# A change to a kernel

A Trainium2 kernel in raw Bass. Each change is traced through the code before it is run; then its result is given, and at the end why.

## The inputs

From the reference program:

~~~python
D_MODEL = 1024
BATCH = 1
SEQ = 256
DEPTH = 2
MEM_LEN = 256
HEAD_DIM = 64
EPS = 1e-6
A_WIDTH = D_MODEL // 2
A_HEADS = A_WIDTH // HEAD_DIM
MOBA_BLOCK = 256
MOBA_TOPK = 3
MOBA_QCHUNK = 64
B_HEADS = 4
B_VW = D_MODEL // 4
B_DV = B_VW // B_HEADS
B_DK = B_DV // 2
B_KW = B_HEADS * B_DK
GATE_RANK = 16
GATE_TEMP = 16.0
GLA_CHUNK = 64
M_WIDTH = D_MODEL // 4
M_HEADS = 4
M_DH = M_WIDTH // M_HEADS
IN_SPLITS = (A_WIDTH, A_WIDTH, A_WIDTH, A_WIDTH,
             B_KW, B_KW, B_VW, B_VW, GATE_RANK,
             M_WIDTH, M_WIDTH)
IN_PROJ = sum(IN_SPLITS)
DEPTH_2 = 1
HG_HEADS = 8
HG_KDIM = 128
HG_VDIM = 128
HG_CHUNK = 64
HG_WIDTH_K = HG_HEADS * HG_KDIM
HG_WIDTH_V = HG_HEADS * HG_VDIM
MLA_HEADS = 8
MLA_Q_RANK = 384
MLA_KV_RANK = 256
MLA_NOPE = 128
MLA_ROPE = 64
MLA_VDIM = 128
MLA_QK_DIM = MLA_NOPE + MLA_ROPE
ROPE_THETA = 10000.0
Q_BLOCK = 128
N_BRANCH = 2
IN_COLS = sum(IN_SPLITS_2)
N_GROUPS = 8
EXPERTS_PER_GROUP = 8
TOP_K_IN_GROUP = 2
EXPERT_FF = 512
def setup_inputs(seed=0):
    out = dict(first_inputs(seed))
    for name, value in second_inputs(seed + 1).items():
        if name != "x":
            out[name + "_2"] = value
    return out
def setup_inputs(seed=0):
    import zlib
    import numpy as np
    out = dict(_drawn_inputs(seed))
    spreads = {}
    factors = {'g_pre': 4.266,
     'g_q_moba': 3.509,
     'g_k_moba': 7.122,
     'g_gla_out': 5.162,
     'g_mem': 8.0,
     'g_q_mem': 8.0,
     'g_k_mem': 7.326,
     'attn_norm_w_2': 3.013,
     'hg_out_norm_w_2': 21.8,
     'mla_q_norm_w_2': 8.0,
     'mla_kv_norm_w_2': 8.0,
     'router_group_b_2': 32.232,
     'router_expert_b_2': 46.352,
     'final_norm_w_2': 8.084,
     'hg_lower_bound_2': 4.0,
     'ffn_norm_w_2': 8.0,
     'router_group_w_2': 4.666,
     'router_expert_w_2': 4.92,
     'expert_w1_2': 4.604,
     'expert_w3_2': 4.298,
     'expert_w2_2': 4.328}
    for name, (base, spread) in spreads.items():
        noise = np.random.default_rng([zlib.crc32(name.encode()), seed]).standard_normal(out[name].shape)
        drawn = base * np.exp(spread * noise) if base else spread * noise
        out[name] = __import__('jax').numpy.asarray(drawn.astype(out[name].dtype))
    for name, factor in factors.items():
        out[name] = (out[name] * factor).astype(out[name].dtype)
    return out
~~~

## The kernel

This version passes the check below. Parts that the changes do not touch are left out, as marked.

~~~python
from collections import deque
from contextlib import ExitStack, nullcontext
import concourse.bass as bass
from concourse import mybir
F32 = mybir.dt.float32
I32 = mybir.dt.int32
F32R = mybir.dt.float32r
ALU = mybir.AluOpType
ACTF = mybir.ActivationFunctionType
AXX = mybir.AxisListType.X
D = 1024
NE = 64
# ... lines 13 to 25 left out
for _n, _w in [("ident", 128), ("U", 512), ("UX", 256), ("MB", 128), ("Dm", 384), ("CM", 384), ("Lt", 128),
# ... lines 27 to 68 left out
    def at(self, *name):
        return (None, 0) if self.dry else self.value[name]
# ... lines 71 to 77 left out
    def wait_ge(self, sem, value):
        if sem is not None and self.met.get(sem.name, 0) < value:
            self.met[sem.name] = value
            self.e.wait_ge(sem, value)
# ... lines 82 to 93 left out
class Plan:
    def __init__(self):
        self.steps, self.pool, self.filled, self.turns = [], deque(range(8)), [0] * 8, {}
# ... lines 97 to 99 left out
    def get(self):
        b = self.pool.popleft()
        self.filled[b] += 1
        return b, self.filled[b]
    def put(self, *banks):
        self.pool.extend(b for b, _ in banks)
# ... lines 106 to 143 left out
def order_of_work(uses):
# ... lines 145 to 223 left out
        B = get()
# ... lines 225 to 227 left out
    def step(*what, banks=(), buffers=()):
        def one():
            add(*what)
            put(*banks)
# ... lines 232 to 248 left out
        through = set()
# ... lines 250 to 353 left out
    def layer(l):
# ... lines 355 to 423 left out
        def outs():
# ... lines 425 to 430 left out
            for h, k in [(h, k) for ks in BY_TURN for h in range(2) for k in ks]:
# ... lines 432 to 435 left out
                if k == 3:
                    add("residual", l, h, bs[h])
# ... lines 438 to 457 left out
        B = get()
# ... lines 459 to 617 left out
        live, before = [], None
# ... lines 619 to 675 left out
    def ends():
# ... lines 677 to 689 left out
        add("residual", 2, 0, bs)
# ... lines 691 to 705 left out
        add("residual", 2, 1, bs)
        A, B = get(), get()
# ... lines 708 to 717 left out
def program(nc, A, out, cap=CAP):
    with ExitStack() as ctx:
        def sem(n):
            return ctx.enter_context(nc.semaphore(n))
# ... lines 722 to 731 left out
        banks = [ctx.enter_context(nc.psum_tensor(f"ps{i}", [128, 512], F32)) for i in range(8)]
        def ps(B):
            return banks[B[0]]
# ... lines 735 to 743 left out
        xk = oG
# ... lines 745 to 846 left out
        ident = c("ident")
# ... lines 848 to 855 left out
        pe_moe, pe_x = sem("pe_moe"), sem("pe_x")
# ... lines 857 to 861 left out
        dve_route, dve_moe = sem("dve_route"), sem("dve_moe")
        fp_x, fv_x, fp_up, fp_turn, fp_down, fa_silu, fa_norm, fv_hid, fv_turned, fv_sum, fv_norm, fv_out, f_out = (
            sem(n) for n in ("fp_x", "fv_x", "fp_up", "fp_turn", "fp_down", "fa_silu", "fa_norm", "fv_hid", "fv_turned", "fv_sum", "fv_norm",
                             "fv_out", "f_out"))
        uses = streams(A)
        plan = order_of_work(uses)
        book = Book()
        mark, at, ever = book.mark, book.at, book.ever
        NU = len(uses)
        def slot_of(u):
            s = 6 if u == NU - 1 else u % 2
            return slots[s][:, 0:uses[u][2] * uses[u][3]].rearrange("p (k n) -> p k n", k=uses[u][2])
        def columns(u, k, half):
            plane = slot_of(u)[:, k, :]
            if uses[u][0] == "fold":
                return in_runs(plane, 8)[:, :, 4 * half:4 * half + 4]
            return plane if half is None else plane[:, 512 * half:512 * half + 512]
        def landed(u, k=0):
            if u == 0:
                return s_first[k // 4], 16
            if u == NU - 1:
                return s_w[6], 16
            return s_w[u % 2], 16 * ((u + 1) // 2)
        RING = [7, 8, 1 - NU % 2, 4, NU % 2, 6, 2, 3, 5]
        NR = len(RING)
        EARLY = [len(range(2, NU - 1, 2)), len(range(1, NU - 1, 2)), 0, 0, 0, 0, 1, 0, 0]
        def expert_slot(m):
            k = 8 if m % 3 < 2 else 4
            return slots[RING[m % NR]].rearrange("p (k n) -> p k n", k=k)
        def expert_landed(m):
            s = RING[m % NR]
            return s_w[s], 16 * (EARLY[s] + m // NR + 1)
        def operand(lhs, k):
            if lhs[0] == "o":
                hi, lo = os_[k // 4]
                return hi[:, k % 4, :], lo[:, k % 4, :], ("T", lhs, k // 2 * 2)
            hi, lo = {"h": hr, "om": hr, "m": mTr, "oa": oar, "y": oar}[lhs[0]]
            return hi[:, k, :], lo[:, k, :], ("T", {"h": lhs[-1], "m": "mem"}.get(lhs[0], lhs[0]), k // 2 * 2)
        def turned(n, k2):
            pair = slice(k2, k2 + 2)
            if n in (0, 1, 2):
                return x, p(("gpre0", "gpre1", "gattn")[n])[:, pair], hr[0][:, pair, :], hr[1][:, pair, :]
            if n == "mem":
                return memx, None, mTr[0][:, pair, :], mTr[1][:, pair, :]
            if n == "oa":
                return oG, p("ghg")[:, pair], oar[0][:, pair, :], oar[1][:, pair, :]
            if n == "om":
                return om, None, hr[0][:, pair, :], hr[1][:, pair, :]
            if n == "y":
                return y, None, oar[0][:, pair, :], oar[1][:, pair, :]
            hi, lo = os_[k2 // 4]
            g = p(f"ggla{n[1]}")[:, 4:6] if k2 == 4 else None
            return oG, g, hi[:, k2 % 4:k2 % 4 + 2, :], lo[:, k2 % 4:k2 % 4 + 2, :]
        def in_runs(ap, n):
            return ap.rearrange("p (c k) -> p c k", k=n)
        def by_place(ap, n):
            return ap.rearrange("p (c k) -> p k c", k=n)
        ring = mem(184, 3072)
        SEGS = {"mem": [(0, 0, 256), (1, 256, 256)], "moba": [(0, 0, 128), (1, 128, 256)], "mla": [(0, 0, 128), (1, 128, 256)]}
        HEADS = {"mem": 4, "moba": 8, "mla": 8}
        BEFORE = {("moba", 0): ("mem", 0), ("mem", 1): ("moba", 0), ("moba", 1): ("mem", 1)}
        def place(a, i, what):
            wid = 512 if a[0] == "mem" else 384
            nS, nP = (0, 3) if a[0] == "mem" else (2, 4)
            j = {"S": i % 2, "P": nS + i % nP, "T": nS + nP + i % 2}[what]
            return ring[:, j * wid:j * wid + wid], nP
        def stats(i):
            return asm[:, i % 8 * 4:i % 8 * 4 + 2], asm[:, i % 8 * 4 + 2:i % 8 * 4 + 4]
        HEADWISE = {"qm": (4, 256), "mk": (4, 256), "q": (8, 512), "k": (8, 512)}
        def linear(l):
            return attb, EXb, KXb, QXb
# ... lines 933 to 939 stand in the diff
                b, n = B
                w.wait_ge(*ever("outA", b, n - 1))
                w.wait_ge(*ever("outV", b, n - 1))
            def turns(B, src, n, names):
                for j in range(n):
                    i = e.transpose(ps(B)[:, j * 128:j * 128 + 128], src[:, j * 128:j * 128 + 128], ident)
                i.then_inc(mark(pe_turn, ("in", *B), *names), 1)
            for kind, *s in plan.steps:
                if kind == "mult":
                    q, lhs, k, jobs, first, final = s
                    hi, lo, ready = operand(lhs, k)
                    wh, wl = RW[q % NRW]
                    w.wait_ge(*at("lo", q))
                    w.wait_ge(*at(*ready))
                    for j, (t, c0, n, B, o) in enumerate(jobs):
                        if first and o == 0:
                            room(B)
                        last = j == len(jobs) - 1 or jobs[j + 1][3] != B
                        for m, (hp, wp) in enumerate(((hi, wh), (hi, wl), (lo, wh))):
                            st, en = first and m == 0 and o == 0, final and m == 2
                            if t is None:
                                i = e.matmul(ps(B)[:, o:o + 256], wp[:, 0, c0:c0 + 128], hp, start=st, stop=en,
                                             skip_group_check=True)
                            else:
                                i = e.matmul(ps(B)[:, o:o + n], hp[:, t * 128:t * 128 + 128], wp[:, 0, c0:c0 + n], start=st,
                                             stop=en, skip_group_check=True)
                        names = ([("in", *B)] if final and last else []) + ([("used", q)] if j == len(jobs) - 1 else [])
                        if names:
                            i.then_inc(mark(pe_mult, *names), 1)
                elif kind == "turn":
                    n, k2, B = s
                    src = turned(n, k2)[0]
                    w.wait_ge(s_id, 16)
                    if n == 0:
                        w.wait_ge(s_x[k2 // 4], 16)
                    elif n == "mem":
                        w.wait_ge(s_mem, 16)
                    elif n in (1, 2):
                        w.wait_ge(*at("new x", n - 1, k2 // 4, 0))
                        w.wait_ge(*at("new x", n - 1, k2 // 4, 1))
                    elif n == "oa":
                        w.wait_ge(*at("oh", 1))
                    elif n == "om":
                        w.wait_ge(*at("fin", ("mla",), 7))
                    elif n == "y":
                        w.wait_ge(*at("y", k2 // 4))
                    elif k2 == 4:
                        w.wait_ge(*at("ob", n[1], 1))
                    elif k2 == 6:
                        w.wait_ge(*at("fin", ("mem", n[1]), 3))
                    else:
                        w.wait_ge(*at("gated", n[1], k2))
                    room(B)
                    for k in range(2):
                        for t in range(2):
                            i = e.transpose(ps(B)[:, k * 256 + t * 128:k * 256 + t * 128 + 128],
                                            src[:, t, (k2 + k) * 128:(k2 + k) * 128 + 128], ident)
                    i.then_inc(mark(pe_turn, ("in", *B)), 1)
                elif kind == "decay":
                    l, B, _ = s
                    w.wait_ge(*at("rb", l))
                    w.wait_ge(s_gu[l], 16)
                    room(B)
                    for t in range(2):
                        i = e.matmul(ps(B)[:, t * 128:t * 128 + 128], rbT[0:16, t * 128:t * 128 + 128],
                                     wgu[0:16, l * 128:l * 128 + 128], start=True, stop=True)
                    i.then_inc(mark(pe_full, ("in", *B)), 1)
                elif kind == "turn k":
                    l, what, t, nt, B = s
                    w.wait_ge(*at("normed", what, l, t))
                    room(B)
                    turns(B, ntb[nt[1]], HEADWISE[what][1] // 128, [("F", *nt)])
                elif kind == "scores":
                    a, i, B = s
                    r = slice(64 * (i % 2), 64 * (i % 2) + 64)
                    if a[0] == "mem":
# ... lines 1016 to 1018 left out
                        room(B)
# ... lines 1020 to 1022 left out
                    elif a[0] == "moba":
# ... lines 1024 to 1026 left out
                        room(B)
                        e.matmul(ps(B)[:, 0:128], qT[r, i // 2, 0:128], kT1[r, i // 2, 0:128], start=True, stop=True)
                        m = e.matmul(ps(B)[:, 128:384], qT[r, i // 2, 128:256], kT1[r, i // 2, 0:256], start=True, stop=True)
                    else:
# ... lines 1031 to 1036 left out
                        room(B)
# ... lines 1038 to 1042 left out
                elif kind == "turn p":
# ... lines 1044 to 1046 left out
                    room(B)
                    turns(B, P, P.shape[1] // 128, [("pt", a, i)])
                elif kind == "values":
# ... lines 1050 to 1055 left out
                    room(B)
# ... lines 1057 to 1062 left out
                elif kind == "gla decay":
# ... lines 1064 to 1066 left out
                    room(B)
                    e.matmul(ps(B)[:, :], lfb[:, t, :], c("U"), start=True, stop=True).then_inc(mark(pe_lin, ("in", *B)), 1)
                    room(DX)
                    e.matmul(ps(DX)[:, 0:128], lfb[:, t, :], c("UX")[:, t * 128:t * 128 + 128], start=True,
                             stop=True).then_inc(mark(pe_lin, ("in", *DX)), 1)
                elif kind in ("gla near", "gla far"):
# ... lines 1073 to 1076 left out
                    if kind == "gla near":
                        w.wait_ge(*at("qe", *Q[0]))
                        room(P0)
                        e.matmul(ps(P0)[:, :], KE[:, 384:512], QE_[Q[0][1]], start=True, stop=True).then_inc(
                            mark(pe_lin, ("F", *Q[0])), 1)
                        room(P1)
# ... lines 1083 to 1092 left out
                elif kind == "gla cross":
# ... lines 1094 to 1096 left out
                    room(CX)
                    e.matmul(ps(CX)[:, :], KXb, QXb, start=True, stop=True).then_inc(mark(pe_lin, ("in", *CX)), 1)
                elif kind == "gla out":
# ... lines 1100 to 1104 left out
                    room(O)
# ... lines 1106 to 1111 left out
                elif kind == "spread":
                    B, = s
                    w.wait_ge(*at("diag"))
                    room(B)
# ... lines 1116 to 1118 left out
                elif kind == "turn f":
                    half, t, nt, B = s
                    w.wait_ge(*at("nf", half, t))
                    room(B)
                    turns(B, ntb[nt[1]], 4, [("F", *nt)])
                elif kind == "turn cq":
                    t, nt, B = s
                    w.wait_ge(*at("ncq", t))
                    room(B)
                    turns(B, ntb[nt[1]], 3, [("F", *nt)])
                elif kind == "turn ckv":
                    t, nt, B = s
                    w.wait_ge(*at("nckv", t))
                    room(B)
                    turns(B, ntb[nt[1]], 3, [("F", *nt)])
                elif kind == "turn qp":
                    half, t, nt, B = s
                    w.wait_ge(*at("nqp", half, t))
                    room(B)
                    turns(B, ntb[nt[1]], 2, [("F", *nt)])
                elif kind == "qn":
# ... lines 1140 to 1144 left out
                    room(B)
# ... lines 1146 to 1151 left out
                elif kind == "qp":
                    u, half, t, nt, B = s
                    W = slot_of(u)
                    room(B)
# ... lines 1156 to 1159 left out
                elif kind == "kn":
# ... lines 1161 to 1165 left out
                    room(B)
# ... lines 1167 to 1172 left out
                elif kind == "mla v":
                    u, t, half, B = s
                    W = slot_of(u)
                    room(B)
# ... lines 1177 to 1181 left out
                elif kind == "hg decay":
# ... lines 1183 to 1185 left out
                    room(B)
                    e.matmul(ps(B)[:, :], lf[:, t, h * 128:h * 128 + 128], c("U"), start=True, stop=True).then_inc(
                        mark(pe_lin, ("in", *B)), 1)
                    if h4 == 0:
                        room(DX)
                    e.matmul(ps(DX)[:, h4 * 128:h4 * 128 + 128], lf[:, t, h * 128:h * 128 + 128],
                             c("UX")[:, t * 128:t * 128 + 128], start=True, stop=True).then_inc(
                        mark(pe_lin, *([("in", *DX)] if h4 == 3 else [])), 1)
                elif kind == "hg products":
                    g, t, h4, P0, P1, K, Q = s
                    KE, QE = KE_[K[1]], QE_[Q[1]]
                    w.wait_ge(*at("qe", *Q))
                    w.wait_ge(*at("ke", *K))
                    if h4 == 0:
                        room(P0)
                        room(P1)
                    e.matmul(ps(P0)[:, h4 * 128:h4 * 128 + 128], KE[:, 384:512], QE[:, 0:128], start=True, stop=True)
                    for lev, j0, i0, n in regions():
                        i = e.matmul(ps(P1)[j0:j0 + n, h4 * 128 + i0:h4 * 128 + i0 + n],
                                     KE[:, (lev - 1) * 128 + j0:(lev - 1) * 128 + j0 + n],
                                     QE[:, lev * 128 + i0:lev * 128 + i0 + n], start=True, stop=True, skip_group_check=True)
                    more = [("in", *P0), ("in", *P1)] if h4 == 3 else []
                    i.then_inc(mark(pe_lin, ("F", *K), ("F", *Q), *more), 1)
                elif kind == "hg cross":
                    g, CX = s
                    w.wait_ge(*at("kx2", g))
                    w.wait_ge(*at("qx2", g))
                    room(CX)
                    for h4 in range(4):
                        hs = slice(h4 * 128, h4 * 128 + 128)
                        i = e.matmul(ps(CX)[:, hs], scr[4][:, hs], scr[5][:, hs], start=True, stop=True)
                    i.then_inc(mark(pe_lin, ("in", *CX)), 1)
                elif kind == "hg out":
                    g, t, O = s
                    w.wait_ge(*at("att2", g, t))
                    w.wait_ge(*at("v", g, 0))
                    w.wait_ge(*at("v", g, 1))
                    if t == 1:
                        w.wait_ge(*at("ax2", g))
                    room(O)
                    for h4 in range(4):
                        hs = slice(h4 * 128, h4 * 128 + 128)
                        vs = slice((4 * g + h4) * 128, (4 * g + h4) * 128 + 128)
                        if t == 1:
                            e.matmul(ps(O)[:, hs], scr[2][:, hs], v[:, 0, vs], start=True, stop=False)
                        i = e.matmul(ps(O)[:, hs], scr[t][:, hs], v[:, t, vs], start=t == 0, stop=True)
                    i.then_inc(mark(pe_lin, ("in", *O), *([("pv2", g)] if t else [])), 1)
                elif kind == "turn x":
                    k0, A_, B = s
                    w.wait_ge(*at("used", plan.final["om",]))
                    room(A_)
                    room(B)
                    for t in range(2):
                        w.wait_ge(*at("new x", 2, k0 // 4, t))
                        for k in range(4):
                            i = e.transpose(ps((A_, B)[k // 2])[:, k % 2 * 256 + t * 128:k % 2 * 256 + t * 128 + 128],
                                            xk[:, t, (k0 + k) * 128:(k0 + k) * 128 + 128], ident)
                            if t and k % 2:
                                i.then_inc(mark(pe_turn, ("in", *(A_, B)[k // 2])), 1)
                elif kind == "logits":
                    k0, B = s
                    if k0 == 0:
                        w.wait_ge(s_wr, 32)
                        room(B)
                    for k in range(k0, k0 + 4):
                        w.wait_ge(*at("T", 3, k // 2 * 2))
                        for t in range(2):
                            i = e.matmul(ps(B)[:, t * 128:t * 128 + 72], hT[:, k, t * 128:t * 128 + 128], Wr[:, k, :],
                                         start=k == 0 and t == 0, stop=k == 7, skip_group_check=True)
# ... lines 1255 to 1267 stand in the diff
                for t in range(2):
                    w.wait_ge(*at("oh", "g", g, t))
                    i = e.matmul(B, reach[:, t, :], OH[:, t].bitcast(F32).rearrange("p e s -> p (e s)"), start=t == 0, stop=t == 1)
                i.then_inc(mark(pe_x, ("in r", g)), 1)
            def gather(g, n, k):
                B = first_banks[n % 4][:, 0:256] if g == 0 else B7[:, 256:512]
                if g == 0:
                    for half in range(2):
# ... lines 1276 to 1281 stand in the diff
                    w.wait_ge(*(at("x", g, k - 1) if k else at("r", g)))
                    w.wait_ge(*ever("ct", 8 * (g - 1) + k - 1))
                for t in range(2):
                    w.wait_ge(*at("oh", "g", g, t))
                    hot, ks = OH[:, t].rearrange("p e s -> p (e s)"), slice(k * 128, k * 128 + 128)
                    if g:
                        i = e.matmul(B, xk[:, t, ks], hot.bitcast(F32), start=t == 0, stop=t == 1)
                    else:
                        part = slice(k % 4 * 128, k % 4 * 128 + 128)
                        e.matmul(B, ghi[k // 4][:, t, part], hot, start=t == 0, stop=False)
                        i = e.matmul(B, glo[k // 4][:, t, part], hot, start=False, stop=t == 1)
                i.then_inc(mark(pe_x, ("in x", g, k)), 1)
            def up(ex, which):
                q = ex % 8 * 32
                B = (B4, B5)[which]
# ... lines 1297 to 1302 stand in the diff
                    for j in range(4):
                        k = 2 * j + i
                        w.wait_ge(*at("x", ex // 8, k))
                        o = e.matmul(B[32 * j:32 * j + 32, :], Xs[:, k, q:q + 32], Wn[:, k, :], start=i == 0, stop=i == 1)
                o.then_inc(mark(pe_moe, ("up", ex, which), ("expert", m)), 1)
            def combine(ex, h):
                w.wait_ge(*at("ct", ex))
# ... lines 1310 to 1320 stand in the diff
                for t in range(2):
                    for h in range(2):
                        w.wait_ge(*at("ys", ex, h))
                        e.matmul(acc[t][h][:, :], CT[ex % 2][:, t * 128:t * 128 + 128], Ys[:, h * 512:h * 512 + 512],
                                 start=False, stop=True).then_inc(mark(pe_moe, ("sum", t, h)), 1)
            def down(ex, h):
                B, m = (B4, B5)[h], 3 * ex + 2
                W2 = expert_slot(m)
                w.wait_ge(*at("hid", ex))
                w.wait_ge(*expert_landed(m))
                w.wait_ge(*at("h", ex, h))
                for j in range(4):
                    i = e.matmul(B[32 * j:32 * j + 32, :], hid[ex % 2][:, 32 * j:32 * j + 32], W2[:, j, h * 512:h * 512 + 512],
                                 start=True, stop=True)
                i.then_inc(mark(pe_moe, ("y", ex, h), *([("expert", m)] if h else [])), 1)
            def turn_h(ex, h):
                w.wait_ge(*at("h", ex, h))
                if h:
                    w.wait_ge(*at("sil", ex))
                elif ex:
                    w.wait_ge(*at("hid", ex - 1))
                for j in range(4):
                    i = e.matmul(B6[:, 128 * h + 32 * j:128 * h + 32 * j + 32], (H1s, H3s)[h][:, j * 128:j * 128 + 128], c("S4"),
                                 start=True, stop=True)
                i.then_inc(mark(pe_moe, ("h turned", ex, h)), 1)
            def turn_c(ex):
                g = ex // 8
                w.wait_ge(*at("oc", g))
                if ex:
                    w.wait_ge(*at("ct", ex - 1))
                if g < 7:
                    w.wait_ge(*at("x", g + 1, ex % 8))
                for t in range(2):
                    for j in range(4):
                        i = e.matmul(B7[32 * j:32 * j + 32, t * 128:t * 128 + 128], OC[:, t, ex % 8], ident, start=True, stop=True)
                i.then_inc(mark(pe_moe, ("in ct", ex)), 1)
            scales(0)
            for n, k in enumerate(FIRST):
                gather(0, n, k)
            for ex in range(NE - 1):
                g = ex // 8
                up(ex, 0)
                if ex:
                    combine(ex - 1, 0)
                up(ex, 1)
                if ex == 1:
                    w.wait_ge(*at("mxr"))
                    w.wait_ge(*at("hid", 0))
                    e.transpose(B6[0:1, 0:128], mxr, ident).then_inc(mark(pe_moe, ("worst",)), 1)
                    w.wait_ge(*at("worst out"))
                turn_h(ex, 0)
                if ex:
                    combine(ex - 1, 1)
                turn_h(ex, 1)
                if ex == 0:
                    down(ex, 0)
                    down(ex, 1)
                if g < 7:
                    if ex % 8 == 0:
                        scales(g + 1)
                    gather(g + 1, 0, ex % 8)
                else:
                    turn_c(ex)
                if ex:
                    down(ex, 0)
# ... lines 1386 to 1393 stand in the diff
            turn_h(ex, 0)
            combine(ex - 1, 1)
            turn_c(ex)
            up(ex, 1)
            turn_h(ex, 1)
            down(ex, 0)
            down(ex, 1)
            combine_last()
            w.wait_ge(*at("flag"))
            over = e.value_load(flagi[0:1, 0:1])
            with e.If(over > 0):
                w.wait_ge(fv_x, 4)
                for i, B in enumerate((*acc[1], B4, B5)):
                    for k in range(2):
                        for t in range(2):
                            o = e.transpose(B[:, k * 256 + t * 128:k * 256 + t * 128 + 128],
                                            xk[:, t, (2 * i + k) * 128:(2 * i + k) * 128 + 128], ident)
                    o.then_inc(fp_x, 1)
                w.wait_ge(fv_x, 8)
                for n in range(2 * NE):
                    ex, t = divmod(n, 2)
                    for i, B in ((0, B4), (1, B5)):
                        w.wait_ge(f_w[0], 16 * (ex + 1))
                        w.wait_ge(f_w[1], 16 * (ex + 1))
                        w.wait_ge(f_w[2], 16 * (ex + 1))
                        if n:
                            w.wait_ge(fv_hid, n)
                        W = slots[i].rearrange("p (k n) -> p k n", k=8)
                        for k in range(8):
                            o = e.matmul(B[:, :], hT[:, k, t * 128:t * 128 + 128], W[:, k, :], start=k == 0, stop=k == 7)
                    o.then_inc(fp_up, 1)
                    w.wait_ge(fv_hid, n + 1)
                    if n:
                        w.wait_ge(fv_turned, n)
                    for j in range(4):
                        o = e.transpose(B6[:, j * 128:j * 128 + 128], H3s.rearrange("p (f j) -> p j f", j=4)[:, j, :], ident)
                    o.then_inc(fp_turn, 1)
                    w.wait_ge(fv_turned, n + 1)
                    if n:
                        w.wait_ge(fv_sum, 2 * n)
                    W = slots[2].rearrange("p (k n) -> p k n", k=4)
                    for h in range(2):
                        for j in range(4):
                            o = e.matmul(acc[0][h][:, :], Ys[:, j * 128:j * 128 + 128], W[:, j, h * 512:h * 512 + 512],
                                         start=j == 0, stop=j == 3)
                    o.then_inc(fp_down, 1)
            e.end_ifs()
        def scalar(e):
            w = Waits(e)
            table = [None]
            def use(want):
                if want != table[0]:
                    table[0] = want
                    e.preload_act_table_set(want)
            def run(o, i, f, scale=1.0, **more):
                if f in TABLES:
                    use(TABLES[f])
                return e.activation(o, i, f, scale=scale, **more)
            def copy(o, i, scale=1.0):
                return e.activation(o, i, ACTF.Copy, scale=scale)
            def phase(n):
                for q in ("pe", "act", "dve"):
                    w.wait_ge(*at("end", n, q))
            def root(what, width, *key):
                ms, r0 = (o[:, 0:width] for o in guess[what])
                use(EXP_LN)
                w.wait_ge(*at("ms", *key))
# ... lines 1461 to 1472 left out
            for kind, *s in plan.steps:
# ... lines 1474 to 1482 left out
                elif kind == "turn":
# ... lines 1484 to 1489 left out
                    elif n == "om":
                        w.wait_ge(*at("used", plan.final["h", 2]))
                    elif n == "y":
                        w.wait_ge(*at("used", plan.final["oa",]))
# ... lines 1494 to 1500 left out
                elif kind == "split":
                    q, = s
                    u, kp, n, half = plan.pieces[q]
# ... lines 1504 to 1584 left out
                elif kind == "exp":
# ... lines 1586 to 1597 left out
                    B = plan.scores[a, i]
# ... lines 1599 to 1675 left out
                elif kind == "residual":
                    l, half, bs = s
                    cs = slice(half * 512, half * 512 + 512)
                    for t in range(2):
                        w.wait_ge(*at("new x", l, half, t))
                        run(ntb[t] if l == 2 else oG[:, t, cs], (xk if l == 2 else x)[:, t, cs], ACTF.Square,
                            accum_out=squares[:, 2 * half + t:2 * half + t + 1]).then_inc(
                            mark(act_norm, ("squares", l, half, t)), 1)
                elif kind == "parts":
                    half, t = s
                    cs = slice(half * 512, half * 512 + 512)
                    w.wait_ge(*at("new x", 2, half, t))
                    copy(ghi[half][:, t, :], xk[:, t, cs]).then_inc(mark(act_moe, ("ghi", half, t)), 1)
# ... lines 1689 to 1799 left out
            for ex in range(NE):
                w.wait_ge(*at("up", ex, 0))
                w.wait_ge(*ever("h turned", ex - 1, 0))
                copy(H1s.rearrange("p (j f) -> p j f", j=4), B4[:, :].rearrange("p (f j) -> p j f", j=4)).then_inc(
# ... lines 1804 to 1806 left out
                run(sil[ex % 2], B6[:, 0:128], ACTF.Silu).then_inc(mark(act_moe, ("sil", ex)), 1)
                if ex == NE - 1:
                    use(EXP_LN)
                for h in range(1 + (ex == NE - 1)):
                    w.wait_ge(*at("y", ex, h))
                    w.wait_ge(*ever("combined", ex - 1, h))
                    copy(Ys[:, 512 * h:512 * h + 512], (B4, B5)[h][:, :]).then_inc(mark(act_moe, ("ys", ex, h)), 1)
            def end_squares(t, h):
                w.wait_ge(*at("sum", t, h))
                run(dump[t + 2 * h], acc[t][h][:, :], ACTF.Square,
# ... lines 1817 to 1835 left out
            with e.If(over > 0):
                w.wait_ge(*at("out", 1, 1))
                e.preload_act_table_set(SILU)
                for n in range(2 * NE):
# ... lines 1840 to 1843 left out
                    e.activation(H1s, B4[:, :], ACTF.Silu, scale=SS[3][:, n % 2:n % 2 + 1]).then_inc(fa_silu, 1)
# ... lines 1845 to 1854 left out
        def vector(e):
# ... lines 1856 to 1921 left out
            def low(half, t):
                cs = slice(half * 512, half * 512 + 512)
                w.wait_ge(*at("order", t))
                w.wait_ge(*at("new x", 2, half, t))
# ... lines 1926 to 1928 left out
                tt(glo[half][:, t, :], xk[:, t, cs], ghi[half][:, t, :].bitcast(F32), ALU.subtract).then_inc(
                    mark(dve_route, ("glo", half, t)), 1)
            for kind, *s in plan.steps:
# ... lines 1932 to 1974 left out
                elif kind == "split":
                    q, = s
                    u, kp, n, part = plan.pieces[q]
# ... lines 1978 to 2200 left out
                elif kind == "residual":
                    l, half, bs = s
                    for t in range(2):
                        o, i = x[:, t, half * 512:half * 512 + 512], ps(bs[t])[:, :]
                        w.wait_ge(*at("in", *bs[t]))
                        if l == 2:
                            w.wait_ge(*at("order", t))
                            o, i = xk[:, t, half * 512:half * 512 + 512].rearrange("p (k c) -> p k c", k=4), by_place(i, 4)
                        else:
                            w.wait_ge(*(at("new x", l - 1, half, t) if l else (s_x[half], 16)))
                        tt(o, o, i, ALU.add).then_inc(mark(dve_out, ("new x", l, half, t), ("outV", *bs[t])), 1)
                elif kind == "order":
                    t, = s
                    for half in range(2):
                        w.wait_ge(*at("new x", 1, half, t))
                    for k in (0, 2, 4, 6):
                        w.wait_ge(*at("T", "oa", k))
                    copy(xk[:, t, :].rearrange("p (k c) -> p k c", k=8), by_place(x[:, t, :], 8)).then_inc(
# ... lines 2219 to 2251 left out
                elif kind == "spread":
                    w.wait_ge(*at("rstd", "row", 2))
                    for t in range(2):
                        o = ts(diag[:, t, :], ident, SS[2][:, t:t + 1], None, ALU.mult)
# ... lines 2256 to 2303 left out
                    half, sq = s
                    cs = slice(half * 512, half * 512 + 512)
                    for t in range(2):
                        w.wait_ge(*at("hg silu", half, t))
                        w.wait_ge(*at("og", half, t))
                        names = [("oh", half)] if t else []
                        tt(oG[:, t, cs], sqb[sq[t][1]], oG[:, t, cs], ALU.mult).then_inc(mark(dve_out, ("F", *sq[t]), *names), 1)
                elif kind == "branch a":
                    half, bs = s
                    phase("mixers")
                    for t in range(2):
                        w.wait_ge(*at("in", *bs[t]))
                        w.wait_ge(*at("sa", t, half))
                        cs = slice(half * 512, half * 512 + 512)
                        tt(y[:, t, cs], ps(bs[t])[:, :], sa[:, t, cs], ALU.mult).then_inc(
                            mark(dve_out, ("ya", t, half), ("outV", *bs[t])), 1)
                elif kind == "branch b":
                    half, bs = s
                    cs = slice(half * 512, half * 512 + 512)
                    for t in range(2):
                        w.wait_ge(*at("in", *bs[t]))
                        w.wait_ge(*at("sb", t, half))
                        tt(sb_[:, t, cs], sb_[:, t, cs], ps(bs[t])[:, :], ALU.mult).then_inc(mark(dve_out, ("outV", *bs[t])), 1)
                        w.wait_ge(*book.newest)
                        tt(y[:, t, cs], y[:, t, cs], sb_[:, t, cs], ALU.add).then_inc(
                            mark(dve_out, *([("y", half)] if t else [])), 1)
                elif kind == "end":
                    book.also("end", s[0], "dve")
            rsqrt("late", SS[3], "row", 3)
            low(1, 0)
            phase(2)
            for t in range(2):
                o = stt(Lg[:, t, :], ps(plan.logits)[:, t * 128:t * 128 + 72], SS[3][:, t:t + 1], p("rbias"), ALU.mult, ALU.add)
            o.then_inc(mark(dve_route), 1)
            def preceding(v8, o):
                d4 = pairs.rearrange("p (t e f) -> p t e f", t=2, e=8)
                w.wait_ge(*book.newest)
                tt(d4, bc(v8, 2, 8), bc(v8, 3, 8), ALU.subtract).then_inc(mark(dve_route), 1)
                w.wait_ge(*book.newest)
                tt(d4, d4, bc(c("tie").rearrange("p (e f) -> p e f", e=8), 1, 2), ALU.is_ge).then_inc(mark(dve_route), 1)
                w.wait_ge(*book.newest)
                total(o, d4, ALU.add).then_inc(mark(dve_route), 1)
                w.wait_ge(*book.newest)
            gl = Lg[:, :, 0:8]
            preceding(gl, before_g)
            ts(ohg, before_g, 0.5, None, ALU.is_lt).then_inc(mark(dve_route), 1)
            w.wait_ge(*book.newest)
            t4 = tmp.rearrange("p (t g e) -> p t g e", t=2, g=8)
            tt(t4, Lg[:, :, 8:72].rearrange("p t (g e) -> p t g e", g=8), bc(ohg, 3, 8), ALU.mult).then_inc(mark(dve_route), 1)
            w.wait_ge(*book.newest)
            total(es, tmp.rearrange("p (t g e) -> p t e g", t=2, g=8), ALU.add).then_inc(mark(dve_route), 1)
            preceding(es, before_e)
            for t in range(2):
                o = stt(Sel[:, t, :].rearrange("p (g e) -> p g e", g=8), bc(before_e[:, t, :], 1, 8), 1.5, bc(ohg[:, t, :], 2, 8),
                        ALU.is_lt, ALU.mult)
            o.then_inc(mark(dve_route, ("sel",)), 1)
            for t in range(2):
                o = ts(reach[:, t, :], c("ones"), SS[3][:, t:t + 1], None, ALU.mult)
            o.then_inc(mark(dve_route, ("reach",)), 1)
            low(1, 1)
            w.wait_ge(*at("ranks"))
            stt(rk, banks[6][:, 0:128].rearrange("p (t e) -> p t e", t=2), 1.0, Sel, ALU.add, ALU.mult).then_inc(
                mark(dve_route, ("ranks out",)), 1)
            w.wait_ge(*book.newest)
            def onehots(g):
                w.wait_ge(*ever("in x", g - 1, 7))
                w.wait_ge(*ever("oc", g - 1))
                for t in range(2):
# ... lines 2372 to 2378 stand in the diff
                for t in range(2):
                    w.wait_ge(*at("oh", "g", g, t))
                w.wait_ge(*at("cw"))
                w.wait_ge(*ever("in ct", 8 * g - 1))
                for t in range(2):
                    o = tt(OC[:, t], OH[:, t].bitcast(F32), bc(Cw[:, t, 8 * g:8 * g + 8], 2, CAP), ALU.mult)
                o.then_inc(mark(dve_moe, ("oc", g)), 1)
            def gathered(g, n, k):
                B = first_banks[n % 4][:, 0:256] if g == 0 else B7[:, 256:512]
                w.wait_ge(*at("r", g))
                w.wait_ge(*at("in x", g, k))
                if g >= 2:
                    w.wait_ge(*at("up", 8 * g - 9, 1))
                stt(XS[g % 2][:, k, :], B, p("gffn")[:, k:k + 1], R, ALU.mult, ALU.mult).then_inc(mark(dve_moe, ("x", g, k)), 1)
            onehots(0)
            scales(0)
            for n, k in enumerate(FIRST):
                gathered(0, n, k)
            ts(s8, before_e, 1.5, None, ALU.is_lt).then_inc(mark(dve_route), 1)
            total(gmx, gl, ALU.max).then_inc(mark(dve_route), 1)
            total(emx, es, ALU.max).then_inc(mark(dve_route), 1)
            w.wait_ge(*book.newest)
            tt(gx, gl, bc(gmx, 2, 8), ALU.subtract).then_inc(mark(dve_route, ("gx",)), 1)
            tt(es, es, bc(emx, 2, 8), ALU.subtract).then_inc(mark(dve_route, ("es",)), 1)
            w.wait_ge(*at("gx exp"))
            total(gs, gx, ALU.add).then_inc(mark(dve_route), 1)
            w.wait_ge(*book.newest)
            e.reciprocal(gs, gs).then_inc(mark(dve_route), 1)
            w.wait_ge(*at("es exp"))
            total(den, es, ALU.add).then_inc(mark(dve_route), 1)
            w.wait_ge(*book.newest)
            e.reciprocal(den, den).then_inc(mark(dve_route), 1)
            w.wait_ge(*book.newest)
            tt(es, es, bc(den, 2, 8), ALU.mult).then_inc(mark(dve_route), 1)
            w.wait_ge(*book.newest)
            tt(c8, es, s8, ALU.mult).then_inc(mark(dve_route), 1)
            w.wait_ge(*book.newest)
            total(den, c8, ALU.add).then_inc(mark(dve_route), 1)
            w.wait_ge(*book.newest)
            e.reciprocal(den, den).then_inc(mark(dve_route), 1)
            w.wait_ge(*book.newest)
            tt(den, den, gs, ALU.mult).then_inc(mark(dve_route), 1)
            w.wait_ge(*book.newest)
            tt(c8, c8, bc(den, 2, 8), ALU.mult).then_inc(mark(dve_route), 1)
            w.wait_ge(*book.newest)
            tt(Cw.rearrange("p t (g e) -> p t g e", g=8), bc(ohg, 3, 8), bc(c8, 2, 8), ALU.mult).then_inc(
                mark(dve_route, ("cw",)), 1)
            ts(cov, rk, float(cap), None, ALU.is_gt).then_inc(mark(dve_route), 1)
            w.wait_ge(*book.newest)
            tt(cov, cov, Cw, ALU.mult).then_inc(mark(dve_route), 1)
            w.wait_ge(*book.newest)
            for t in range(2):
                o = ts(cov[:, t, :], cov[:, t, :], SS[3][:, t:t + 1], None, ALU.mult)
            o.then_inc(mark(dve_route), 1)
            def turned_c(m):
                w.wait_ge(*at("in ct", m))
                w.wait_ge(*ever("combined", m - 2, 1))
                copy(CT[m % 2], B7[:, 0:256]).then_inc(mark(dve_moe, ("ct", m)), 1)
            for m in range(NE):
                g = m // 8
                if m == NE - 1:
                    turned_c(m)
                w.wait_ge(*at("up", m, 1))
                w.wait_ge(*ever("h turned", m - 1, 1))
                copy(H3s.rearrange("p (j f) -> p j f", j=4), B5[:, :].rearrange("p (f j) -> p j f", j=4)).then_inc(
                    mark(dve_moe, ("h", m, 1)), 1)
                if m == 1:
                    total(mxr, rk.rearrange("p t e -> p (t e)"), ALU.max).then_inc(mark(dve_moe, ("mxr",)), 1)
                    w.wait_ge(*at("worst"))
                    total(fl[0:1, 0:1], B6[0:1, 0:128], ALU.max).then_inc(mark(dve_moe, ("worst out",)), 1)
# ... lines 2449 to 2455 left out
                tt(hid[m % 2], sil[m % 2], B6[:, 128:256], ALU.mult).then_inc(mark(dve_moe, ("hid", m)), 1)
                if m == 0:
                    weighted(0)
                if g < 7:
# ... lines 2460 to 2465 left out
                    copy(Ys[:, 512:1024], B5[:, :]).then_inc(mark(dve_moe, ("ys", m, 1)), 1)
# ... lines 2467 to 2470 left out
                if g == 7 and m < NE - 1:
                    w.wait_ge(*at("y", m, 1))
                    w.wait_ge(*ever("combined", m - 1, 1))
                    copy(Ys[:, 512:1024], B5[:, :]).then_inc(mark(dve_moe, ("ys", m, 1)), 1)
            def weigh(t):
                w.wait_ge(*at("end squares", t, 0))
                tt(weighed[:, t, :], acc[t][0][:, :], fw[:, 0:512], ALU.mult).then_inc(mark(dve_norm, ("weighed", t)), 1)
# ... lines 2478 to 2494 left out
            def end_out(t):
                stt(done_[:, t, 512:1024], acc[t][1][:, :], SS["end"][:, t:t + 1], fw[:, 512:1024], ALU.mult, ALU.mult).then_inc(
# ... lines 2497 to 2508 left out
            with e.If(over > 0):
                for t in range(2):
                    for h in range(2):
                        copy(x[:, t, h * 512:h * 512 + 512], acc[t][h][:, :]).then_inc(fv_x, 1)
                for i, B in enumerate((*acc[1], B4, B5)):
# ... lines 2514 to 2516 left out
                for n in range(2 * NE):
                    m, t = divmod(n, 2)
# ... lines 2519 to 2522 left out
                    stt(H3s, B5[:, :], cov[:, t, m:m + 1], H1s, ALU.mult, ALU.mult).then_inc(fv_hid, 1)
# ... lines 2524 to 2526 left out
                    copy(Ys[:, 0:512], B6[:, :]).then_inc(fv_turned, 1)
# ... lines 2528 to 2530 left out
                    for h in range(2):
                        o = x[:, t, h * 512:h * 512 + 512]
                        tt(o, o, acc[0][h][:, :], ALU.add).then_inc(fv_sum, 1)
# ... lines 2534 to 2550 left out
        def sync(e):
# ... lines 2552 to 2555 left out
            def weights(u):
# ... lines 2557 to 2562 left out
                elif u >= 2:
                    w.wait_ge(*at(*plan.ends[u - 2]))
                e.dma_start(slot_of(u), uses[u][1]).then_inc(landed(u)[0], 16)
            def expert(m):
                ex, which = divmod(m, 3)
                src = A[("expert_w1_2", "expert_w3_2", "expert_w2_2")[which]][0, ex]
# ... lines 2569 to 2572 left out
                elif m < 6:
                    w.wait_ge(*at(*plan.ends[(NU - 3, None, NU - 2, NU - 1)[m - 2]]))
                elif m < NR:
                    w.wait_ge(*at("used", len(plan.pieces) - 1))
                else:
                    w.wait_ge(*at("expert", m - NR))
                k = 8 if which < 2 else 4
# ... lines 2580 to 2625 left out
        for engine in (tensor, scalar, vector, sync):
# ... lines 2627 to 2633 left out
def constants():
# ... lines 2635 to 2639 left out
    put("ident", np.eye(128))
# ... lines 2641 to 2711 left out
~~~

## The check

Each version is built for the chip and then run in the instruction-level simulator with its race detector on. The run must end, and the outputs must be finite and agree with the reference within bounds. A version can fail by a data race, a semaphore race, a deadlock, NaN or inf, wrong values, a read of memory that it has not written, or a refusal by the build. The simulator fills memory that was never written with NaN and refuses most reads of bytes that still belong to an earlier tile.

## Change 1, to the kernel above

~~~diff
--- before.py
+++ after.py
@@ -933,7 +933,7 @@
         acc = [[banks[0], banks[1]], [banks[2], banks[3]]]
         B4, B5, B6, B7 = banks[4:8]
         FIRST = (0, 2, 4, 6, 1, 3, 5, 7)
-        first_banks = banks[0], banks[1], banks[2], B7
+        first_banks = B4, B5, B6, B7
         def tensor(e):
             w = Waits(e)
             def room(B):
@@ -1255,13 +1255,22 @@
                     i.then_inc(mark(pe_full, ("logits", k0)), 1)
                 elif kind == "end":
                     book.also("end", s[0], "pe")
+            for t in range(2):
+                for h in range(2):
+                    w.wait_ge(*at("new x", 2, h, t))
+            for b in (0, 1, 2, 3, 4, 7):
+                room((b, plan.filled[b] + 1))
+            for t in range(2):
+                for h in range(2):
+                    e.matmul(acc[t][h][:, :], ident, xk[:, t, :].rearrange("p (k c) -> p c k", k=8)[:, 64 * h:64 * h + 64, :],
+                             start=True, stop=False)
             w.wait_ge(*at("sel"))
             ranks = banks[6][:, 0:128]
             e.matmul(ranks, c("Lt"), Sel.rearrange("p t e -> p (t e)"), start=True, stop=False, skip_group_check=True)
             e.matmul(ranks[:, 64:128], c("ones"), Sel[:, 0, :], start=False, stop=True, skip_group_check=True).then_inc(
                 mark(pe_full, ("ranks",)), 1)
             def scales(g):
-                B = banks[3][:, 0:256] if g == 0 else B7[:, 256:512]
+                B = B7[:, 0:256] if g == 0 else B7[:, 256:512]
                 w.wait_ge(*at("reach"))
                 if g:
                     w.wait_ge(*at("x", g - 1, 7))
@@ -1276,6 +1285,8 @@
                         for t in range(2):
                             w.wait_ge(*at("glo", half, t))
                     w.wait_ge(*at("ranks out"))
+                    if n == 3:
+                        w.wait_ge(*at("r", 0))
                     if n >= 4:
                         w.wait_ge(*at("x", 0, FIRST[n - 4]))
                 else:
@@ -1297,6 +1308,8 @@
                 m = 3 * ex + which
                 Wn, Xs = expert_slot(m), XS[ex // 8 % 2]
                 w.wait_ge(*expert_landed(m))
+                if ex == 0:
+                    w.wait_ge(*at("x", 0, FIRST[4 + which]))
                 if ex:
                     w.wait_ge(*at("ys", ex - 1, which))
                 for i in range(2):
@@ -1310,11 +1323,8 @@
                 w.wait_ge(*at("ys", ex, h))
                 for t in range(2):
                     i = e.matmul(acc[t][h][:, :], CT[ex % 2][:, t * 128:t * 128 + 128], Ys[:, h * 512:h * 512 + 512],
-                                 start=ex == 0, stop=False)
+                                 start=False, stop=False)
                 i.then_inc(mark(pe_moe, ("combined", ex, h)), 1)
-            def residual(t, h):
-                e.matmul(acc[t][h][:, :], ident, xk[:, t, :].rearrange("p (k c) -> p c k", k=8)[:, 64 * h:64 * h + 64, :],
-                         start=False, stop=False)
             def combine_last():
                 ex = NE - 1
                 w.wait_ge(*at("ct", ex))
@@ -1386,8 +1396,6 @@
                     down(ex, 1)
                 if g < 7:
                     turn_c(ex)
-                if 9 <= ex < 13:
-                    residual(*divmod(ex - 9, 2))
             ex = NE - 1
             up(ex, 0)
             combine(ex - 1, 0)
@@ -2372,7 +2380,7 @@
                     tt(OH[:, t], bc(rk[:, t, 8 * g:8 * g + 8], 2, CAP), bc(c("places"), 1, 8), ALU.is_equal).then_inc(
                         mark(dve_moe, ("oh", "g", g, t)), 1)
             def scales(g):
-                B = banks[3][:, 0:256] if g == 0 else B7[:, 256:512]
+                B = B7[:, 0:256] if g == 0 else B7[:, 256:512]
                 w.wait_ge(*at("in r", g))
                 copy(R, B).then_inc(mark(dve_moe, ("r", g)), 1)
             def weighted(g):
~~~

### Trace

1. The hunks in order.
   - `first_banks` moves from banks 0, 1, 2, 7 to banks 4, 5, 6, 7.
   - `tensor` gains four waits on `("new x", 2, h, t)`, `room` on banks 0, 1, 2, 3, 4, 7, and four identity matmuls of `xk` into `acc` with `start=True`, ahead of the `sel` wait.
   - PE `scales(0)` moves from bank 3 to `B7[:, 0:256]`.
   - `gather` at n == 3 gains a wait on `("r", 0)`.
   - `up(0, which)` gains a wait on `("x", 0, FIRST[4 + which])`.
   - `combine` uses `start=False` for every expert, and `residual` goes.
   - The calls at ex 9..12 go.
   - DVE `scales(0)` reads `B7[:, 0:256]`.

2. Identity matmuls, operands. `ident` is [128,128]. `xk[:, t, :]` rearranged to `p c k` and cut to 64 rows of c gives 64*8 = 512 columns, one full bank of fp32. The removed `residual` used the same stationary operand, moving slice and target, so shape and column order match what was summed before. All four pieces of `xk` are written by DVE under `("new x", 2, half, t)`, marked on the add itself; PE now waits on all four. Each slice mixes both halves of `xk[:, t, :]` after the `k=8` rearrangement, so all four pieces are needed and four waits are there. Closed.

3. Does the accumulation stay right? The Trainium skill's PSUM page says a first matmul clears the bits of its bank and quadrants and overwrites, and a later matmul without that flag adds where the bit is set. The identity matmul covers 128 partitions and 512 columns of banks 0..3, so every bit is set. Then `combine(0, h)` adds with `start=False`, up to `combine(62, h)`, and `combine_last` adds with `start=False, stop=True`. The sum has residual plus 64 experts, as before. Does anything else start a group in banks 0..3 between? `gather` now names B4..B7, `scales(0)` B7, `ranks` bank 6, `up`/`down` B4/B5, `turn_h` B6, `turn_c` B7. None touches 0..3. The overflow branch writes `acc` only after `combine_last`, and waits `fv_x` 4 first. Closed.

4. Are old readers of banks 0..3 finished before the identity matmuls? `room((b, plan.filled[b] + 1))` unpacks n = filled + 1, and waits `ever("outA", b, filled)` and `ever("outV", b, filled)`, the evacuation of the last fill. `get` returns `filled[b]` after the increment, so the index is that of the last fill. The residual adds mark `("outV", *bs[t])`. The exception could be the logits bank, read by the `Lg` line whose increment `mark(dve_route)` carries no `outV` name. If `plan.logits` were among banks 0..3, the new matmuls could overwrite it before `Lg`. Which bank it holds depends on the pool turns in left-out lines. The list skips exactly 5 and 6, which fits a logits bank there; in either, the first new write comes after `sel` (ranks) or `ranks out` (gather), both after `Lg` on DVE. Not decidable from the printed lines; nothing printed shows a fault.

5. Can these waits hang? PE has finished every plan step, so its `("end", 2, "pe")` name is already attached by `book.also` to an earlier mark. DVE's `phase(2)` needs that and not the new matmuls. The new waits need `new x` 2 and evacuations, all produced inside plan steps and before `phase(2)` on DVE. No cycle.

6. Bank 5 is now first written by gather n = 1 instead of by `up(0, 1)`, and has no `room`. Gather waits `ranks out`, which DVE reaches after all of its plan steps. For DVE readers of the last transposes, `logits` waits `("T", 3, k // 2 * 2)` for k 0..7, and PE issued those waits itself. Any earlier DVE reader precedes `Lg` and `sel` on that queue, which the skill calls strict FIFO. Bank 6 gets `ranks` after `sel`, as in the passing version. Closed as far as printed lines go.

7. Gather for g = 0. n = 0..3 with k = 0, 2, 4, 6 use B4, B5, B6, B7; n = 4..7 with k = 1, 3, 5, 7 reuse them.
   - n = 2 writes B6, where `ranks` was read: `w.wait_ge(*at("ranks out"))` closes it.
   - n = 3 writes `B7[:, 0:256]`, where `scales(0)` left its scales: DVE `copy(R, B)` marks `("r", 0)`, and the new wait covers it.
   - n = 4..7 wait `x` of FIRST[n - 4], the DVE read of the same bank.
   DVE runs `onehots(0)`, `scales(0)`, then `gathered`; PE issues `scales(0)` before every gather, so `in r` arrives and n = 3 is released. No cycle.

8. Do PE and DVE share a bank in step 7? While DVE reads B4 for n = 0, PE writes B5, B6, then B7, and returns to B4 only after `x`. During `copy(R, B7)` PE may write B4..B6 only. PSUM collisions are per bank and quadrant; none occurs.

9. Hand-over to the experts. `up(0, 0)` writes B4, last filled by n = 4, k = FIRST[4] = 1. Its inner loop begins with k = 0 and would write before k = 1 was read; the new wait on `("x", 0, 1)` closes this. `up(0, 1)` writes B5, last filled by n = 5, FIRST[5] = 3, and waits for it; `up(0, 0)` has already waited all eight. `turn_h(0, 0)` writes B6 (n = 6, k = 5) after those waits. `scales(1)` writes `B7[:, 256:512]` after `("x", 0, 7)`, the last read of B7. Its `start` clears the bits of the bank, and nothing is open there then. Closed.

10. Middle and last trips. At ex = 9..12 only the residual calls vanish; they held no wait or increment. At ex = 62 and 63 nothing else changed. `scales(g)` for g ≥ 1 and gathers in `B7[:, 256:512]` are unaltered. The new matmuls add no semaphore increments, so no counts shift; PE completes matmuls in order, so later `sum` marks cover them.

11. Weighing: every moved bank has a wait on its previous reader, and accumulation starts once per bank. The riskiest new access is the identity matmul into banks 0..3 before `sel`; `room((b, plan.filled[b] + 1))` closes it for ordinary fills, with the logits bank's position as the remaining doubt. The forecast is a pass.

Verdict before the run: it passes the check (chance of passing: 82 in 100).

### Result

The version passed the check. It also gave the right result on a Trainium2 chip.

## Why change 1 passed

A near version failed with a data race:

~~~text
PsumBankConflict: PSUM bank conflict (core 0): PE WRITE(ps4) and the earlier DVE READ(ps4) both use PSUM bank 4, partitions 0-31, and nothing orders them: the earlier instruction is DVE instruction #977 and engine PE is only synchronized with DVE instructions through #976.
[cut]
~~~

From that version to this one:

~~~diff
--- before.py
+++ after.py
@@ -1309,4 +1309,6 @@
                 Wn, Xs = expert_slot(m), XS[ex // 8 % 2]
                 w.wait_ge(*expert_landed(m))
+                if ex == 0:
+                    w.wait_ge(*at("x", 0, FIRST[4 + which]))
                 if ex:
                     w.wait_ge(*at("ys", ex - 1, which))
~~~

The place most easily broken is the hand-over of bank 4 from the first gathers to the first expert. With `first_banks = B4, B5, B6, B7`, gather n = 4 (k = `FIRST[4]` = 1) fills B4, and DVE reads it in `gathered(0, 4, 1)`. `up(0, 0)` writes B4 next, and its inner order is k = 0, 2, 4, 6, 1, 3, 5, 7. The wait on its first write is `at("x", 0, 0)`, which the read of n = 0 already meets.

The near version lacks `w.wait_ge(*at("x", 0, FIRST[4 + which]))`. There PE had waited last for `FIRST[3]` = 6, at gather n = 7. The next DVE read is that of n = 4, likely #977, with #976 the read for k = 6. The first `up` matmul writes `B[0:32]`, the message's partitions 0-31 of ps4. The message names bank, engines and #977, not the source lines.

The rule comes from the message, and the Trainium skill's PSUM page agrees: two engines on one bank and quadrant must be ordered, by bank rather than by address. The added wait orders this pair. Before change 1 the gathers used no B4.

The running sum survives because each identity matmul starts its bank once, and every `combine` uses `start=False`.

The trace in hindsight. Step 9 decided it: it saw that `up(0, 0)` begins with k = 0 and "would write before k = 1 was read", exactly the near version's fault, and named the wait that closes it. It also rightly noted that `up(0, 0)` has waited for all eight `x` before `up(0, 1)`, so the wait for `which` = 1 (k = 3) adds no order.



Step 4 guessed that skipping banks 5 and 6 "fits a logits bank there"; step 6 rested partly on left-out readers of bank 5. The pass settles that the race detector found no unordered access in those places; it does not show which bank holds the logits. Step 11 ranked the identity matmuls as riskiest, while the near run broke at the hand-over of step 9.

To carry over. When a change moves early PSUM tiles into banks that a later stage writes, take the later stage's first write in its real loop order, and check that it waits for the last reader of that bank, not only for its own first operand.
